# A change to a kernel

A Trainium2 kernel in raw Bass. Each change is traced through the code before it is run; then its result is given, and at the end why.

## The inputs

From the reference program:

~~~python
D_MODEL = 1024
BATCH = 1
SEQ = 256
DEPTH = 2
N_BRANCH = 4
MIX_W = D_MODEL // N_BRANCH
HEAD_DIM = 64
CONV_A_K = 31
NA_HEADS = MIX_W // HEAD_DIM
NA_ROWS = 8
NA_COLS = 16
GRID_W = 64
DIL_HEADS = MIX_W // HEAD_DIM
DIL_PAIRS = ((128, 1), (512, 4), (2048, 16))
SWA_Q_HEADS = MIX_W // HEAD_DIM
SWA_KV_HEADS = SWA_Q_HEADS // 2
SWA_WINDOW = 128
Q_BLOCK = 128
ROPE_THETA = 500000.0
ROPE_DIMS = HEAD_DIM // 4
D_FF = 2816
FFN_CONV_K = 3
EPS = 1e-6
NEG_INF = -1e30
IN_SIZES = (
    N_BRANCH * D_MODEL,
    2 * MIX_W,
    3 * NA_HEADS * HEAD_DIM,
    3 * DIL_HEADS * HEAD_DIM,
    SWA_Q_HEADS * HEAD_DIM,
    2 * SWA_KV_HEADS * HEAD_DIM,
)
N_IN = sum(IN_SIZES)
IN_SPLITS = [int(s) for s in np.cumsum(IN_SIZES)[:-1]]
DEPTH_2 = 1
CHUNK = 128
SSD_INNER = D_MODEL
SSD_HEADDIM = 64
SSD_HEADS = SSD_INNER // SSD_HEADDIM
SSD_GROUPS = 2
SSD_STATE = 128
SSD_CONV = 4
SSD_CONV_DIM = SSD_INNER + 2 * SSD_GROUPS * SSD_STATE
LRU_WIDTH = D_MODEL
LRU_BLOCKS = 4
def setup_inputs(seed=0):
    out = dict(first_inputs(seed))
    for name, value in second_inputs(seed + 1).items():
        if name != "x":
            out[name + "_2"] = value
    return out
def setup_inputs(seed=0):
    import zlib
    import numpy as np
    out = dict(_drawn_inputs(seed))
    spreads = {}
    factors = {'g_mix': 3.23,
     'gate_b': 8.0,
     'a_conv_b': 4.246,
     'a_ln_g': 3.628,
     'a_ln_b': 8.0,
     'na_qn': 8.0,
     'na_kn': 8.0,
     'na_rpb': 3.077,
     'dil_qn': 8.0,
     'dil_kn': 8.0,
     'swa_qn': 8.0,
     'swa_kn': 8.0,
     'swa_sink': 8.0,
     'ffn_conv_b': 4.457,
     'norm_mix_2': 3.556,
     'ssd_conv_b_2': 5.661,
     'ssd_norm_2': 29.068,
     'lru_conv_b_2': 8.386,
     'lru_b_a_2': 35.22,
     'lru_b_i_2': 50.322,
     'norm_ffn_2': 14.743,
     'ffn_conv_b_2': 21.062,
     'norm_final_2': 23.243,
     'ssd_d_2': 64.0}
    for name, (base, spread) in spreads.items():
        noise = np.random.default_rng([zlib.crc32(name.encode()), seed]).standard_normal(out[name].shape)
        drawn = base * np.exp(spread * noise) if base else spread * noise
        out[name] = __import__('jax').numpy.asarray(drawn.astype(out[name].dtype))
    for name, factor in factors.items():
        out[name] = (out[name] * factor).astype(out[name].dtype)
    return out
~~~

## The kernel

This version passes the check below. Parts that the changes do not touch are left out, as marked.

~~~python
from contextlib import ExitStack, contextmanager
import numpy as np
import concourse.bass as bass
from concourse import mybir
F32 = mybir.dt.float32
F32R = mybir.dt.float32r
ALU = mybir.AluOpType
ACT = mybir.ActivationFunctionType
AX = mybir.AxisListType.X
P = 128
T = 256
D = 1024
CH = D // P
# ... lines 14 to 16 left out
RING = 4
# ... lines 18 to 30 left out
LN_AT = 2
# ... lines 32 to 76 left out
        self.n, self.loops, self.n_loops, self.last = {}, [], 0, None
# ... lines 78 to 84 left out
    def skip(self, sem, k=1, role="wait"):
        self.n[(sem.name, role)] = self.n.get((sem.name, role), 0) + k * STEP.get(sem.name, 1)
    def next(self, sem, k=1, role="wait"):
        self.skip(sem, k, role)
        return self.value(sem, role)
    def inc(self, sem, k=1):
        self.skip(sem, k, "made")
        self.last = sem
        return k * STEP.get(sem.name, 1)
# ... lines 94 to 99 left out
        before = dict(self.n)
# ... lines 101 to 108 left out
def program(nc, t, per_trip, found, blocks=3):
    with ExitStack() as ctx:
        def sb(name, n, dt=F32):
            return ctx.enter_context(nc.sbuf_tensor(name, [P, n], dt))
        def signal(name, step=1):
            sem = ctx.enter_context(nc.semaphore(name))
            STEP[sem.name] = step
            return sem
        raw = [sb(f"raw{s}", D) for s in range(RING)]
        w_hi = [sb(f"w_hi{s}", D, F32R) for s in range(RING)]
        w_lo = [sb(f"w_lo{s}", D, F32R) for s in range(RING)]
        both = sb("both", 2 * CH * T, F32R)
        h_hi, h_lo = (both, 0), (both, 1)
# ... lines 122 to 125 left out
        common = sb("common", NK0)
# ... lines 127 to 132 left out
        A2R, _ = columns([("v", 2 * D), ("y", CH * T), ("p", 2 * W15)])
# ... lines 134 to 142 left out
        def a2(name, lo, n, parts=P, table=A2):
            lo = lo + table[name]
            return arena[0:parts, lo:lo + n] if isinstance(lo, int) else arena[0:parts, bass.ds(lo, n)]
        def ar(name, lo, n, parts=P):
            return a2(name, lo, n, parts, A2R)
        def c2(name, lo, n, parts=P):
            return a2("consts", K2[name] + lo, n, parts)
        def p2(name, lo=0, n=1, parts=P):
            lo = lo + P2[name]
            return prm[0:parts, lo:lo + n] if isinstance(lo, int) else prm[0:parts, bass.ds(lo, n)]
        def seg(h):
            return a2("seg", h % 8 * W15, W15) if h % 8 < 3 else c2("sel", (h % 8 - 3) * W15, W15)
        def ck(name, lo, n, parts=P):
# ... lines 156 to 168 left out
        def mixed_turned(g, pair, k, lo=0, n=T):
# ... lines 170 to 183 left out
        def bank(b, lo=0, n=512):
            return psum[:, b * 512 + lo:b * 512 + lo + n]
        def tok(buf, half, lo=0, n=D):
            return buf[:, half * D + lo:half * D + lo + n]
        def slot(s):
            return bank(4 + s, 0, T)
        def turned_chunk(c, lo=0, n=T):
# ... lines 191 to 196 left out
        def raw_chunk(c, slots, lo=0, n=T):
# ... lines 198 to 200 left out
        def merged_turned(pair, c, lo=0, n=T):
            return bank(4 + pair[c % 2], c // 2 % 2 * T + lo, n)
        result = arena[:, 2 * CH * T:3 * CH * T]
        ident, ones, ones256 = (common[:, K0[n]:K0[n] + P] for n in ("ident", "ones", "ones256"))
# ... lines 205 to 207 left out
        def chunk(buf, c, n=1):
            if isinstance(buf, tuple):
                return part_of(buf, c, 0, T)
            return buf[:, c * T:(c + n) * T] if isinstance(c, int) else buf[:, bass.ds(c * T, n * T)]
        raw_full = [signal(f"raw_full{s}", 16) for s in range(RING)]
        hi_ready, lo_ready = signal("hi_ready"), signal("lo_ready")
        unit_done = signal("unit_done")
        slot_free = signal("slot_free")
        act_free = signal("act_free")
        x_in = [signal(f"x_in{q}", 16) for q in range(4)]
        loaded, consts1_full = signal("loaded", 16), signal("consts1_full", 16)
# ... lines 219 to 224 stand in the diff
        vec, act_own = signal("vec"), signal("act_own")
        gate_done = signal("gate_done")
        acc_done = signal("acc_done")
        x_ready, sq_ready, stat_ready = signal("x_ready"), signal("sq_ready"), signal("stat_ready")
# ... lines 229 to 232 left out
        hhi_ready, hlo_ready = signal("hhi_ready"), signal("hlo_ready")
# ... lines 234 to 253 left out
        seg_ready, dec_ready, m_ready, yh_ready, ys_ready = (
            signal(n) for n in ("seg_ready", "dec_ready", "m_ready", "yh_ready", "ys_ready"))
# ... lines 256 to 264 left out
        total_units = t["units"].shape[0] - DEPTH * PAD1
        block = ctx.enter_context(nc.Block())
        @block.sync
        def _(sp):
            d = Desk(sp, "sp", per_trip, found)
# ... lines 270 to 276 stand in the diff
                sp.wait_ge(lo_ready, d.next(lo_ready))
                first, step, n = GROUP_UNITS[u // RING - 1]
                part = u % RING
                lo = part * D // RING
                if n == 2:
                    first, lo = first + part // 2, part % 2 * D // 2
                unit = t["units"][at + first:at + first + step * (n - 1) + 1:step, :, lo:lo + D // n].rearrange("u p c -> p u c")
                sp.dma_start(raw[s][:, :].rearrange("p (u c) -> p u c", u=n), unit).then_inc(raw_full[s], d.inc(raw_full[s]))
            def load_four(first, step, part, s):
                sp.wait_ge(hi_ready, d.next(hi_ready))
                sp.wait_ge(lo_ready, d.next(lo_ready))
                unit = t["units"][first:first + 3 * step + 1:step, :, part * T:(part + 1) * T].rearrange("u p c -> p u c")
                sp.dma_start(raw[s][:, :].rearrange("p (u c) -> p u c", u=4), unit).then_inc(raw_full[s], d.inc(raw_full[s]))
            def load_three_and_one(first, part, s):
                sp.wait_ge(hi_ready, d.next(hi_ready))
                sp.wait_ge(lo_ready, d.next(lo_ready))
                three = t["units"][first:first + 3, :, part * T:(part + 1) * T].rearrange("u p c -> p u c")
                sp.dma_start(raw[s][:, 0:3 * T].rearrange("p (u c) -> p u c", u=3), three).then_inc(raw_full[s], d.inc(raw_full[s]))
                sp.dma_start(raw[s][:, 3 * T:4 * T], t["units"][first + BRANCH_AT[3], :, part * T:(part + 1) * T])\
                    .then_inc(raw_full[s], d.inc(raw_full[s]))
            def load(index, s):
                sp.wait_ge(hi_ready, d.next(hi_ready))
                sp.wait_ge(lo_ready, d.next(lo_ready))
                unit = t["units"][index] if isinstance(index, int) else t["units"][bass.ds(index, 1)].rearrange("a p c -> p (a c)")
                sp.dma_start(raw[s][:, :], unit).then_inc(raw_full[s], d.inc(raw_full[s]))
            for s in range(RING):
                load_group(0, RING + s, s)
            sp.dma_start(ck("cos", 0, NK1 - K1["cos"]), t["consts1"][:, K1["cos"]:]).then_inc(consts1_full, d.inc(consts1_full))
            for layer in range(DEPTH):
                at = layer * (UNITS1 + PAD1)
                mixed = UNITS_BEFORE + 4 * CH
                done = 0 if layer else 2 * RING
# ... lines 309 to 338 left out
            def load_columns(first, k, s):
                sp.wait_ge(hi_ready, d.next(hi_ready))
                sp.wait_ge(lo_ready, d.next(lo_ready))
                at, lo = third + first + k // 8 * 8 + k // 4 % 2, k % 4 * T
                unit = t["units"][at:at + 7:2, :, lo:lo + T].rearrange("u p c -> p u c")
                sp.dma_start(raw[s][:, :].rearrange("p (u c) -> p u c", u=4), unit).then_inc(raw_full[s], d.inc(raw_full[s]))
# ... lines 345 to 353 left out
            for b in range(4):
                done = result_act if b % 2 else result_dve
                sp.wait_ge(done, d.next(done))
                sp.dma_start(t["out"].rearrange("(e c p) t -> p c e t", p=P, e=2)[:, b],
                             result.rearrange("p (e c t) -> p c e t", e=2, c=4)[:, b]).then_inc(stored, d.inc(stored))
            sp.wait_ge(stored, d.made(stored))
        @block.gpsimd
        def _(pool):
            d = Desk(pool, "pool", per_trip, found)
            def low(s):
                pool.wait_ge(hi_ready, d.next(hi_ready))
                pool.wait_ge(unit_done, d.next(unit_done, 1, "slot"))
# ... lines 366 to 375 stand in the diff
                    low(s)
            for s in range(total_units % RING):
                low(s)
        @block.scalar
        def _(act):
            d = Desk(act, "act", per_trip, found)
            units_hi = [0]
            def loads_of(u):
                k = u % UNITS1 - UNITS_BEFORE - 4 * CH
                branch = MIX_UNITS[k] if u < REAL and 0 <= k < 2 * CH else None
                return 1 if branch is None or MIX_ORDER[branch][1] else 2
            def high(n=1):
                for _ in range(n):
                    loads = 1 if d.loops else loads_of(d.n.get((hi_ready.name, "made"), 0))
                    if not d.loops and d.n.get((hi_ready.name, "made"), 0) >= total_units:
                        return
                    s = units_hi[0] % RING
                    units_hi[0] += 1
                    act.wait_ge(raw_full[s], d.next(raw_full[s], loads))
                    act.wait_ge(unit_done, d.next(unit_done, 1, "slot"))
                    act.activation(w_hi[s][:, :], raw[s][:, :], ACT.Copy).then_inc(hi_ready, d.inc(hi_ready))
            def root_mean_square(load):
                act.activation(small[:, 57:58], small[:, 60:61], ACT.Sqrt)
                for half in range(2):
                    for g in range(2):
                        done = act_own if g else part_ready
                        act.wait_ge(x_ready, d.next(x_ready))
                        act.activation(tok(arena, 2 + half, g * 512, 512), tok(x, half, g * 512, 512), ACT.Square,
                                       accum_out=small[:, 8 + 2 * half + g:9 + 2 * half + g]).then_inc(done, d.inc(done))
# ... lines 405 to 413 left out
            def norm(load, gain, ahead=0, new_params=False, beside=0):
# ... lines 415 to 418 left out
                for c in range(CH):
                    if c < 4:
                        act.wait_ge(turned, d.next(turned))
                    else:
                        act.wait_ge(hlo_ready, d.next(hlo_ready))
# ... lines 424 to 427 left out
            def copy_low(k):
                src, dst = low_part(k)
                act.activation(dst, src, ACT.Copy).then_inc(low_out, d.inc(low_out))
            def token_rows_out():
                act.wait_ge(factors, d.next(factors))
                act.activation(rstd[:, :], bank(2, 0, T), ACT.Copy).then_inc(rows_ready, d.inc(rows_ready))
            def late_norm(gain, spare, load=lambda: None):
# ... lines 435 to 441 left out
                for c in range(CH):
                    if c % 4 == 0:
                        act.wait_ge(turned, d.next(turned))
                    if c >= 2:
                        act.wait_ge(hlo_ready, d.next(hlo_ready))
# ... lines 447 to 466 left out
            def opening():
                act.wait_ge(mix_full, d.next(mix_full))
                for c in range(CH):
                    if c % 2 == 0:
# ... lines 471 to 477 stand in the diff
                        .then_inc(act_own, d.inc(act_own))
                act.wait_ge(act_own, d.made(act_own))
                act.activation(small[:, 6:8], small[:, 0:2], ACT.Sqrt, scale=1.0 / D, bias=small[:, 60:61]).then_inc(sd_ready, d.inc(sd_ready))
            def exps(p, h):
# ... lines 482 to 492 left out
            def turned_scores(h):
                act.wait_ge(pt_ready, d.next(pt_ready))
                act.activation(a1("pts", h * 512, 512), bank(2), ACT.Copy).then_inc(pts_ready, d.inc(pts_ready))
            def y_high(p):
# ... lines 497 to 505 stand in the diff
            for layer in range(DEPTH):
                def load_params1():
                    act.dma_start(prm[:, :], t["params1"][layer]).then_inc(params_full, d.inc(params_full))
                if layer:
                    late_norm(lambda c: mix_weight(layer, c), SPARE1, load_params1)
                else:
                    opening()
                act.dma_start(a1("bias", 0, 4 * 2 * T), t["bias1"][layer])\
                    .then_inc(bias_full, d.inc(bias_full))
                def save_gate_bias():
                    act.wait_ge(bias_turned, d.next(bias_turned))
                    act.activation(a1("sc", 0, P)[0:4 * CH], bank(0, 0, P)[0:4 * CH], ACT.Copy).then_inc(act_own, d.inc(act_own))
                    act.wait_ge(d.last, d.made(d.last))
                    act.dma_start(gate_rows1[layer].rearrange("(k x) -> k x", x=P), a1("sc", 0, P)[0:4 * CH]).then_inc(bias_saved, d.inc(bias_saved))
# ... lines 520 to 531 left out
                for k in range(2):
                    act.wait_ge(conv_scaled, d.next(conv_scaled))
                    act.activation(a1("sg", k * T, T), slot(k), ACT.Sigmoid).then_inc(sg_ready, d.inc(sg_ready))
# ... lines 535 to 537 left out
                def spread_gains():
                    act.wait_ge(gain_out, d.next(gain_out))
                    if layer == 0:
                        act.wait_ge(consts1_full, 16)
                        act.wait_ge(gain_out, d.next(gain_out))
                        act.activation(ck("hstat", 0, 4 * ROPE), bank(2, 6 * HD, 4 * ROPE), ACT.Copy).then_inc(act_own, d.inc(act_own))
# ... lines 544 to 570 left out
                def turned_tiles(b, j, n):
                    act.wait_ge(qt_ready, d.next(qt_ready))
                    act.activation(a1("qk", j * T, n * T), bank(b, 0, n * T), ACT.Copy).then_inc(qk_ready, d.inc(qk_ready))
# ... lines 574 to 604 left out
                for p in range(len(PIECES)):
# ... lines 606 to 617 left out
                    if p == LN_AT + 2:
                        act.wait_ge(var_ready, d.next(var_ready))
                        act.activation(rows[:, :], bank(3, 0, T), ACT.Copy).then_inc(var_out, d.inc(var_out))
# ... lines 621 to 631 left out
                    if not more:
# ... lines 633 to 637 left out
                        act.activation(chunk(y_hi, 0, 2), a1("sg", 0, 2 * T), ACT.Copy).then_inc(yhi_ready, d.inc(yhi_ready))
# ... lines 639 to 720 left out
            def next_slot():
                slots[0] += 1
                return (slots[0] - 1) % RING
# ... lines 724 to 844 left out
            for k in range(CH):
# ... lines 846 to 850 left out
                if 2 <= k < CH - 2:
                    act.wait_ge(yh_ready, d.next(yh_ready))
                    load_segments(k + 2)
            d.skip(yh_ready, CH - 4)
            for c in range(CH):
                act.activation(chunk(pre, (c + 2) % RING), slot(take()), ACT.Silu).then_inc(act_free, d.inc(act_free))
# ... lines 857 to 867 left out
            def gate_high(c):
                act.activation(a2("xdt", c * T, T), slot(take()), ACT.Silu).then_inc(act_free, d.inc(act_free))
# ... lines 870 to 884 left out
            def head_high(y):
                act.wait_ge(prod_ready, d.next(prod_ready))
                act.activation(chunk(y_hi, y), ar("y", y * T, T), ACT.Copy).then_inc(yhi2_ready, d.inc(yhi2_ready))
# ... lines 888 to 906 left out
            def merged_highs(first):
                pair = next_slot(), next_slot()
                act.wait_ge(mt_ready, d.next(mt_ready))
                for c in range(first, first + 4):
                    if c - first >= 2:
                        act.wait_ge(mlo_ready, d.next(mlo_ready))
                    act.activation(chunk(y_hi, CH + c), merged_turned(pair, c), ACT.Copy).then_inc(mhi_ready, d.inc(mhi_ready))
# ... lines 914 to 986 left out
        def _(pe):
            d = Desk(pe, "pe", per_trip, found)
            n_units, n_slots = [0], [0]
            def next_slot():
                s = n_slots[0] % RING
                n_slots[0] += 1
                return s
            def mm3(out, hi, lo, r_hi, r_lo, start, stop, **kw):
                pe.matmul(out, hi, r_hi, start=start, stop=False, **kw)
                pe.matmul(out, lo, r_hi, start=False, stop=False, **kw)
                return pe.matmul(out, hi, r_lo, start=False, stop=stop, **kw)
            def blocks_of(w, k):
                return w[:, k * P:(k + 1) * P]
            def unit():
                s = n_units[0] % RING
                n_units[0] += 1
                pe.wait_ge(lo_ready, d.next(lo_ready))
                return s
            def linear_unit(src_hi, src_lo, first=None, free=slot_free):
                s = unit()
                o = slot(next_slot())
                if free is not None:
                    pe.wait_ge(free, d.next(free))
                for c in range(CH):
                    if first is not None:
                        pe.wait_ge(first, d.next(first))
# ... lines 1013 to 1018 stand in the diff
                pe.wait_ge(slot_free, d.next(slot_free))
                for c in range(CH):
                    pe.matmul(bank(4 + k), blocks_of(w_hi[s], c), both[:, 2 * c * T:2 * (c + 1) * T], start=(c == 0), stop=False, skip_group_check=True)
                for c in range(CH):
                    last = pe.matmul(slot(k), blocks_of(w_lo[s], c), chunk(h_hi, c), start=False, stop=(c == CH - 1), skip_group_check=True)
                last.then_inc(unit_done, d.inc(unit_done))
            pair = []
            def value_part(part):
                s = unit()
                if part == 0:
                    pe.wait_ge(slot_free, d.next(slot_free, 2))
                    pair[:] = [next_slot(), next_slot()]
                for half in range(2):
                    for c in range(CH // 2):
                        at = part * (CH // 2) + c, half * P, P
                        last = mm3(slot(pair[half]), part_of(h_hi, *at), part_of(h_lo, *at),
                                   w_hi[s][:, c * T:(c + 1) * T], w_lo[s][:, c * T:(c + 1) * T],
# ... lines 1036 to 1067 left out
            def keep_warm(n):
                with d.loop(n // 8) as _:
                    for _ in range(8):
                        pe.matmul(bank(7, 0, T), zero[:, 0:P], zero[:, :], start=True, stop=True)
            def turn_norm():
                pe.wait_ge(slot_free, d.value(slot_free, "wait", -RING))
# ... lines 1074 to 1112 left out
            def last_two_turning(hi, lo, c, ready):
# ... lines 1114 to 1126 left out
                pe.wait_ge(slot_free, d.value(slot_free, "wait", -RING))
# ... lines 1128 to 1133 left out
            def last_two_feeding(hi, lo):
# ... lines 1135 to 1145 left out
                pe.wait_ge(slot_free, d.value(slot_free, "wait", -RING))
# ... lines 1147 to 1156 left out
            def by_high(c, products):
# ... lines 1158 to 1162 left out
                pe.wait_ge(hlo_ready, d.next(hlo_ready))
                for s, high_out, low_out in products:
                    pe.matmul(low_out, blocks_of(w_hi[s], c), chunk(h_lo, c), start=False, stop=False, skip_group_check=True)
            def conv_pair():
                pair = []
                for _ in range(2):
                    pair.append((unit(), next_slot()))
                    pe.wait_ge(slot_free, d.next(slot_free))
                outs = [slot(k) for _, k in pair]
                by_high(0, [(s, o, o) for (s, _), o in zip(pair, outs)])
                for c in range(1, CH):
                    pe.wait_ge(hlo_ready, d.next(hlo_ready))
# ... lines 1175 to 1182 left out
            def feed_forward(n):
                pair = []
                for _ in range(2):
                    pair.append((unit(), next_slot()))
                    pe.wait_ge(slot_free, d.next(slot_free))
                by_high(0, [(s, slot(k), bank(4 + k, T, T)) for s, k in pair])
                for c in range(1, CH):
                    pe.wait_ge(hlo_ready, d.next(hlo_ready))
# ... lines 1191 to 1205 left out
                with d.loop(n // RING - 1) as _:
# ... lines 1207 to 1211 left out
            keep_warm(16)
            pe.wait_ge(loaded, d.next(loaded))
            pe.sem_inc(unit_done, RING)
            for c in range(CH):
                if c % 2 == 0:
                    pe.wait_ge(x_in[c // 2], d.next(x_in[c // 2]))
                for half in range(2):
                    src = pre if c < 4 else arena
                    last = pe.transpose(bank(2 * half + c // 4, c % 4 * P, P),
                                        src[:, c % 4 * T + half * P:c % 4 * T + (half + 1) * P], ident)
# ... lines 1222 to 1237 stand in the diff
                d.skip(rows_ready)
                def group_unit(g, part):
                    s = unit()
                    if part == 0:
                        free = slot_free if g < 2 else act_free
                        pe.wait_ge(free, d.next(free, 2))
                        next_slot(), next_slot()
                    for half in range(2):
                        for c in range(2):
                            at = 2 * part + c, half * P, P
                            n = GROUP_UNITS[g][2]
                            hi, lo = (w[s].rearrange("p (u c x) -> p c u x", u=n, c=2)[:, c] for w in (w_hi, w_lo))
                            last = mm3(group_bank(g, half).rearrange("p (u x) -> p u x", u=n), part_of(h_hi, *at), part_of(h_lo, *at), hi, lo,
# ... lines 1251 to 1312 left out
                for p in range(len(PIECES)):
# ... lines 1314 to 1323 left out
                    if p in (LN_AT + 1, LN_AT + 2):
# ... lines 1325 to 1330 left out
                        done = mean_ready if p == LN_AT + 1 else var_ready
                        last.then_inc(done, d.inc(done))
# ... lines 1333 to 1343 left out
                def branch_unit(n):
                    s = unit()
                    pe.wait_ge(slot_free, d.next(slot_free, 2))
# ... lines 1347 to 1359 left out
                def turn_mixed(g):
                    pe.wait_ge(merged_ready, d.next(merged_ready))
                    pair = None
                    if g:
                        pe.wait_ge(slot_free, d.next(slot_free, 2))
# ... lines 1365 to 1481 left out
            def ssd_heads(k):
                b = 2 + k % 2
                if k >= 2:
                    pe.wait_ge(ys_ready, d.next(ys_ready))
                for h in (2 * k, 2 * k + 1):
                    lo = h % 2 * HD
                    pe.wait_ge(m_ready, d.next(m_ready))
                    pe.matmul(psum[lo:lo + HD, b * 512:b * 512 + T], a2("xdt", h * HD, HD), seg(h)[:, 0:T], start=True, stop=False)
                    last = pe.matmul(psum[lo:lo + HD, b * 512 + P:b * 512 + T], a2("xdt", D + h * HD, HD), seg(h)[:, T:W15], start=False, stop=True)
                last.then_inc(yh_ready, d.inc(yh_ready))
            for k in range(CH + 1):
                if k < CH:
# ... lines 1494 to 1500 stand in the diff
                for half in range(2):
                    last = pe.matmul(bank(0, half, 1), a2("seg", c % 4 * T + half * P, P), ones[:, 0:1],
                                     start=(c == 0 and half == 0), stop=(c == CH - 1 and half == 1), skip_group_check=True)
                return last
            for c in range(CH):
                if c:
                    linear_unit(h_hi, h_lo, free=slot_free if c < RING else act_free)
                if c in (1, 2):
                    pe.wait_ge(ys_ready, d.next(ys_ready))
# ... lines 1510 to 1567 left out
            def turn_merged(first):
                pe.wait_ge(slot_free, d.next(slot_free, 2))
# ... lines 1570 to 1598 left out
        def _(dve):
# ... lines 1600 to 1610 left out
            def norm(gain, new_params=False):
# ... lines 1612 to 1614 left out
                for c in range(CH):
                    dve.wait_ge(hhi_ready, d.next(hhi_ready))
                    dve.scalar_tensor_tensor(chunk(h_lo, c), turned_chunk(c), prm[:, gain + c:gain + c + 1], chunk(h_hi, c).bitcast(F32), ALU.mult, ALU.subtract)\
                        .then_inc(hlo_ready, d.inc(hlo_ready))
                d.skip(turned, 4)
            def residual():
                for q in range(4):
# ... lines 1622 to 1626 left out
                    dve.tensor_tensor(part, part, bank(q), ALU.add).then_inc(x_ready, d.inc(x_ready))
# ... lines 1628 to 1631 left out
            def add_low(k):
                dve.wait_ge(low_out, d.next(low_out))
                dve.tensor_tensor(slot(k), slot(k), low_part(k)[1], ALU.add).then_inc(vec, d.inc(vec))
            def scale_sum(k):
                dve.tensor_tensor(slot(k), slot(k), rstd[:, :], ALU.mult).then_inc(sum_ready, d.inc(sum_ready))
# ... lines 1637 to 1647 left out
            def free_slot(done):
                dve.wait_ge(done, d.made(done))
                dve.sem_inc(slot_free, d.inc(slot_free))
            def late_norm(gain, spare, root):
                def h_low(c):
                    dve.wait_ge(hhi_ready, d.next(hhi_ready))
                    dve.scalar_tensor_tensor(chunk(h_lo, c), raw_chunk(c, spare), gain(c), chunk(h_hi, c).bitcast(F32), ALU.mult, ALU.subtract)\
                        .then_inc(hlo_ready, d.inc(hlo_ready))
                def add(q):
                    part = tok(x, q // 2, q % 2 * 512, 512)
                    dve.tensor_tensor(part, part, bank(q), ALU.add).then_inc(x_ready, d.inc(x_ready))
# ... lines 1659 to 1662 left out
                dve.tensor_scalar(small[:, 3:4], small[:, 1:2], 1.0 / D, EPS, ALU.mult, ALU.add).then_inc(rest_ready, d.inc(rest_ready))
# ... lines 1664 to 1672 left out
            def product(b, up, gate, homes, freed):
# ... lines 1674 to 1681 left out
                if freed:
                    dve.wait_ge(flo_ready, d.made(flo_ready))
                    dve.sem_inc(slot_free, d.inc(slot_free, freed))
# ... lines 1685 to 1719 left out
            def weights(p, h):
                c = 16 * (p % 2) + 8 * h
                dve.wait_ge(exp_ready, d.next(exp_ready))
                if PIECES[p][0] >= SWA_TILE:
                    dve.tensor_tensor(small[:, c + 4:c + 6], small[:, c + 4:c + 6], small[:, c + 6:c + 8], ALU.add)\
# ... lines 1725 to 1730 left out
            def y_low(p):
                dve.wait_ge(yhi_ready, d.next(yhi_ready))
                cy = PIECES[p][4]
                dve.tensor_tensor(chunk(y_lo, cy), bank(3, T, T), chunk(y_hi, cy).bitcast(F32), ALU.subtract)\
                    .then_inc(ylo_ready, d.inc(ylo_ready))
            dve.memset(zero[:, :].bitcast(F32), 0.0).then_inc(vec, d.inc(vec))
            dve.memset(a1("u", 0, 2 * (T + TAPS - 1)), 0.0).then_inc(vec, d.inc(vec))
            dve.memset(small[:, 60:61], EPS).then_inc(init, d.inc(init))
            dve.sem_inc(slot_free, RING)
            for c in range(CH):
# ... lines 1741 to 1750 stand in the diff
                    dve.tensor_copy(tok(x, half, g * 512, 512), bank(2 * half + g)).then_inc(x_ready, d.inc(x_ready))
            dve.wait_ge(sd_ready, d.next(sd_ready))
            dve.reciprocal(small[:, 48:50], small[:, 6:8]).then_inc(root_rows, d.inc(root_rows))
            d.skip(slot_free, RING, "made")
            d.skip(unit_done, RING)
            for layer in range(DEPTH):
                if layer:
                    late_norm(lambda c: mix_weight(layer, c), SPARE1, 48)
                dve.wait_ge(rows_ready, d.next(rows_ready))
                for k in range(RING):
                    if k == 3:
                        dve.wait_ge(sg_ready, d.next(sg_ready, 2))
                        dve.sem_inc(slot_free, d.inc(slot_free, 2))
                    dve.wait_ge(unit_done, d.next(unit_done))
                    done = vec if k >= 2 else conv_scaled
                    dve.tensor_tensor(slot(k), slot(k), rstd[:, :], ALU.mult).then_inc(done, d.inc(done))
                dve.wait_ge(params_full, d.next(params_full))
                dve.wait_ge(vec, d.made(vec))
                for k in range(2):
                    lo = k * (T + TAPS - 1) + TAPS // 2
                    dve.tensor_tensor(a1("u", lo, T), slot(2 + k), a1("sg", k * T, T), ALU.mult)\
                        .then_inc(slot_free if k else vec, d.inc(slot_free if k else vec, 2 if k else 1))
                dve.wait_ge(slot_free, d.made(slot_free))
# ... lines 1774 to 1787 left out
                def rope(g):
# ... lines 1789 to 1804 left out
                    for half in range(2):
                        dve.wait_ge(vec, d.made(vec, 1))
                        dve.tensor_tensor(whole[half], whole[half], other[half], ALU.add).then_inc(vec, d.inc(vec))
# ... lines 1808 to 1815 left out
                def gate_sums(k):
# ... lines 1817 to 1823 left out
                    dve.sem_inc(slot_free, d.inc(slot_free, 2))
# ... lines 1825 to 1871 left out
                def mix(k):
# ... lines 1873 to 1877 left out
                    for half in range(2):
                        here = bank(4 + pair[half])
                        out = mixed_tokens(half, g * 512, 512) if first else here
                        dve.scalar_tensor_tensor(out, gate_home(k, half), 1.0, here, ALU.add, ALU.mult).then_inc(vec, d.inc(vec))
                    if not first:
                        for half in range(2):
                            dve.wait_ge(vec, d.made(vec, 1))
                            part = mixed_tokens(half, g * 512, 512)
                            done = merged_ready if half and k % 4 == 3 else vec
                            dve.tensor_tensor(part, part, bank(4 + pair[half]), ALU.add).then_inc(done, d.inc(done))
                    dve.wait_ge(d.last, d.made(d.last))
                    dve.sem_inc(slot_free, d.inc(slot_free, 2))
                def mixed_lows(g, pair):
# ... lines 1891 to 1894 left out
                    if g:
                        dve.wait_ge(mlo_ready, d.made(mlo_ready))
                        dve.sem_inc(slot_free, d.inc(slot_free, 2))
# ... lines 1898 to 1907 left out
                def ffn(j, b, first=False, last=False):
# ... lines 1909 to 1916 left out
                    def last_tap(k, dst, done):
                        dve.scalar_tensor_tensor(dst[:, 0:T - 1], slot(2 * b + k)[:, 1:T], at(k, 2), buf[k][:, 0:T - 1], ALU.mult, ALU.add)\
                            .then_inc(done, d.inc(done))
# ... lines 1920 to 1959 left out
            def next_slot():
                slots[0] += 1
                return (slots[0] - 1) % RING
# ... lines 1963 to 1972 left out
            def release(k=1):
                dve.wait_ge(slot_free, d.made(slot_free))
                dve.memset(small[:, 59:60], 0.0).then_inc(slot_free, d.inc(slot_free, k))
# ... lines 1976 to 1978 left out
            def softplus_argument():
                dve.wait_ge(turn_ready, d.next(turn_ready))
                dve.tensor_scalar(bank(3, 2 * HEADS, CH), p2("lam", 0, CH), -1.0, None, ALU.mult).then_inc(vec, d.inc(vec))
# ... lines 1982 to 1984 left out
                dve.scalar_tensor_tensor(soft, relu, -2.0, bank(3, 0, NSOFT), ALU.mult, ALU.add).then_inc(soft_in, d.inc(soft_in))
            def softplus_ratio():
                dve.wait_ge(soft_exp, d.next(soft_exp))
                dve.tensor_scalar(s_at, bank(2, 0, NSOFT), 2.0, None, ALU.add).then_inc(vec, d.inc(vec))
# ... lines 1989 to 1996 left out
            def softplus_series(first, last):
                for k in range(first, last - 2, -2):
                    dve.wait_ge(vec, d.made(vec))
                    dve.scalar_tensor_tensor(soft, soft, 1.0 / k, q_at, ALU.add, ALU.mult).then_inc(vec, d.inc(vec))
            def softplus_result():
                dve.wait_ge(vec, d.made(vec))
                dve.scalar_tensor_tensor(t_at, soft, 1.0, ratio, ALU.add, ALU.mult).then_inc(vec, d.inc(vec))
# ... lines 2004 to 2023 left out
                shifted_taps(a2("xbc", c * T, T), s, "ssd_conv", c, 5, 4, conv_done)
# ... lines 2025 to 2039 left out
            for b in range(4):
# ... lines 2041 to 2055 left out
                dve.tensor_copy(a2("qk", b * T, T), slot(s)).then_inc(slot_free, d.inc(slot_free))
# ... lines 2057 to 2062 left out
            for q in range(4):
                s = take()
                dve.tensor_copy(a2("qk", (RING + q) * T, T), slot(s)).then_inc(slot_free, d.inc(slot_free))
# ... lines 2066 to 2089 left out
            def free_gates():
                dve.wait_ge(act_out, d.next(act_out, 2))
                next_slot(), next_slot()
                dve.sem_inc(slot_free, d.inc(slot_free, 2))
            def gated_rows(g, pair, first=False, final=False):
                d.skip(unit_done, 4)
                dve.wait_ge(unit_done, d.next(unit_done, 4))
                for half in range(2):
                    here, done = bank(4 + pair[half]), branch_out if half else vec
                    out = merged_tokens(half, g * 512, 512) if first else here
                    dve.tensor_tensor(out, here, pre[:, half * 512:(half + 1) * 512], ALU.mult).then_inc(done, d.inc(done))
                if not first:
                    dve.wait_ge(vec, d.made(vec))
                    dve.wait_ge(branch_out, d.made(branch_out))
                    for half in range(2):
                        part, done = merged_tokens(half, g * 512, 512), merged_ready if half and final else vec
                        dve.tensor_tensor(part, part, bank(4 + pair[half]), ALU.add).then_inc(done, d.inc(done))
# ... lines 2107 to 2109 left out
                dve.sem_inc(slot_free, d.inc(slot_free, 2))
            def decay_arguments(k):
                dve.wait_ge(seg_full[k % 4], d.next(seg_full[k % 4], 2))
                for e in range(2):
                    h = 2 * k + e
                    for half in range(2):
                        dve.tensor_scalar(bank(e, half * T, T - half * P), seg(h)[:, half * P:T], a2("tab", (2 + half) * HEADS + h, 1), 0.0, ALU.subtract, ALU.min)\
# ... lines 2117 to 2122 left out
            for g in range(2):
                free_gates()
                if g:
                    dve.wait_ge(cbm_ready, d.made(cbm_ready))
                    decay_arguments(0)
                    masked(0)
# ... lines 2129 to 2145 stand in the diff
                        dve.tensor_copy(ar("v", half * D + (k - 1) * P, 2 * P), slot(next_slot()))\
                            .then_inc(slot_free, d.inc(slot_free))
            dve.wait_ge(ys_ready, d.made(ys_ready))
            for c in range(CH):
                d.skip(unit_done)
                next_slot()
                dve.wait_ge(act_free, d.next(act_free))
                dve.tensor_tensor(a2("xbc", c * T, T), a2("xbc", c * T, T), chunk(pre, (c + 2) % RING), ALU.mult)\
                    .then_inc(prod_ready, d.inc(prod_ready))
                dve.wait_ge(pm2_ready, d.next(pm2_ready))
                tmp = chunk(mixf, c % 2)
# ... lines 2157 to 2161 left out
                dve.tensor_tensor(a2("qk", c * T, T), a2("qk", c * T, T), tmp, ALU.add)\
# ... lines 2163 to 2182 left out
                        dve.scalar_tensor_tensor(a2("xbc", c * T, T), a2("xbc", c * T, T), p2("ssd_g", c), bank(0, 0, T), ALU.mult, ALU.mult)\
# ... lines 2184 to 2187 left out
                        dve.tensor_tensor(chunk(y_lo, CH + 2 * q, 2), a2("xbc", 2 * q * T, 2 * T), chunk(y_hi, CH + 2 * q, 2).bitcast(F32), ALU.subtract)\
# ... lines 2189 to 2226 left out
            dve.sem_inc(slot_free, d.inc(slot_free, RING))
# ... lines 2228 to 2263 left out
def constants():
    q = np.arange(T)
    common = np.zeros((P, NK0), np.float32)
# ... lines 2267 to 2313 left out
def block1_layout(a):
    units, params, bias = [], [], []
# ... lines 2316 to 2334 left out
        units.append(np.stack(lag2([(u,) for u in wb], wo)))
# ... lines 2336 to 2378 left out
def block2_layout(a):
    w = a["w_in_2"][0]
    o = np.cumsum([0, 1024, 1536, 16, 1024, 1024, 512, 512, 1024, 1024, 3072])
    z, xbc, dt, ly, lx, qk, v, g, gates = (cols(w, np.arange(lo, hi)) for lo, hi in (
# ... lines 2383 to 2392 left out
    units = [lx, dt, xbc, interleave(lru, qk[:4]), qk[4:], ly, gb[1], v, z, g, gb[0], gb[2], wo, ff]
# ... lines 2394 to 2412 left out
def kernel(**inputs):
# ... lines 2414 to 2416 left out
    units, params1, bias1 = block1_layout(a)
    units2, params2 = block2_layout(a)
    units += units2
    common, k1 = constants()
# ... lines 2421 to 2434 left out
~~~

## The check

Each version is built for the chip and then run in the instruction-level simulator with its race detector on. The run must end, and the outputs must be finite and agree with the reference within bounds. A version can fail by a data race, a semaphore race, a deadlock, NaN or inf, wrong values, a read of memory that it has not written, or a refusal by the build. The simulator fills memory that was never written with NaN and refuses most reads of bytes that still belong to an earlier tile.

## Change 1, to the kernel above

~~~diff
--- before.py
+++ after.py
@@ -219,6 +219,7 @@
         params_full = signal("params_full", 16)
         bias_full, gate_b_full = signal("bias_full", 16), signal("gate_b_full", 16)
         bias_turned, bias_saved = signal("bias_turned"), signal("bias_saved", 16)
+        first_hi, first_lo = signal("first_hi"), signal("first_lo")
         mix_full, conv_scaled = signal("mix_full", 16), signal("conv_scaled")
         gate_sum, tanh_ready = signal("gate_sum"), signal("tanh_ready")
         init = signal("init")
@@ -270,7 +271,9 @@
             for q in range(4):
                 sp.dma_start(chunk(pre if q < 2 else arena, 2 * (q % 2), 2).rearrange("p (c t) -> p c t", c=2),
                              t["x"].rearrange("(c p) t -> p c t", p=P)[:, 2 * q:2 * q + 2, :]).then_inc(x_in[q], d.inc(x_in[q]))
-            for s in range(RING):
+            for lo in (0, D // 2):
+                sp.dma_start(raw[0][:, lo:lo + D // 2], t["units"][RING // 2, :, lo:lo + D // 2]).then_inc(raw_full[0], d.inc(raw_full[0]))
+            for s in range(1, RING):
                 sp.dma_start(raw[s][:, :], t["units"][(s + RING // 2) % RING]).then_inc(raw_full[s], d.inc(raw_full[s]))
             def load_group(at, u, s):
                 sp.wait_ge(hi_ready, d.next(hi_ready))
@@ -366,10 +369,10 @@
                 pool.tensor_tensor(w_lo[s][:, 0:D // 2], raw[s][:, 0:D // 2], w_hi[s][:, 0:D // 2].bitcast(F32), ALU.subtract)
                 pool.tensor_tensor(w_lo[s][:, D // 2:D], raw[s][:, D // 2:D], w_hi[s][:, D // 2:D].bitcast(F32), ALU.subtract)\
                     .then_inc(lo_ready, d.inc(lo_ready))
-            d.skip(hi_ready)
-            d.skip(unit_done, 1, "slot")
-            pool.wait_ge(lo_ready, d.next(lo_ready))
-            for s in range(1, RING):
+            d.skip(hi_ready, 2)
+            d.skip(unit_done, 2, "slot")
+            pool.wait_ge(lo_ready, d.next(lo_ready, 2))
+            for s in range(2, RING):
                 low(s)
             with d.loop(total_units // RING - 1) as _:
                 for s in range(RING):
@@ -471,7 +474,12 @@
                         act.wait_ge(x_in[c // 2], d.next(x_in[c // 2]))
                     act.activation(chunk(h_hi, c), input_chunk(c), ACT.Copy, scale=mix_weight(0, c)).then_inc(hhi_ready, d.inc(hhi_ready))
                 d.skip(hlo_ready, CH)
-                high(RING)
+                units_hi[0] += 1
+                act.wait_ge(unit_done, d.next(unit_done, 1, "slot"))
+                for lo, done in ((0, first_hi), (D // 2, hi_ready)):
+                    act.wait_ge(raw_full[0], d.next(raw_full[0]))
+                    act.activation(w_hi[0][:, lo:lo + D // 2], raw[0][:, lo:lo + D // 2], ACT.Copy).then_inc(done, d.inc(done))
+                high(RING - 1)
                 for half in range(2):
                     act.wait_ge(x_ready, d.next(x_ready, 2))
                     act.activation(tok(arena, 2 + half), tok(x, half), ACT.Square, accum_out=small[:, half:half + 1])\
@@ -497,9 +505,9 @@
                 act.wait_ge(o_ready, d.next(o_ready))
                 act.activation(chunk(y_hi, PIECES[p][4]), bank(3, T, T), ACT.Copy).then_inc(yhi_ready, d.inc(yhi_ready))
             d.skip(unit_done, RING)
-            act.dma_start(common[:, :], t["common"]).then_inc(loaded, d.inc(loaded))
             act.dma_start(small[:, 32:32 + DEPTH * CH].rearrange("p (l c) -> p l c", l=DEPTH),
                           t["params1"][:, :, P1["g_mix"]:P1["g_mix"] + CH].rearrange("l p c -> p l c")).then_inc(mix_full, d.inc(mix_full))
+            act.dma_start(common[:, :], t["common"]).then_inc(loaded, d.inc(loaded))
             act.dma_start(prm[:, :], t["params1"][0]).then_inc(params_full, d.inc(params_full))
             act.wait_ge(init, d.next(init))
             act.activation(small[:, 57:58], small[:, 60:61], ACT.Sqrt)
@@ -1013,6 +1021,17 @@
                     last = mm3(o, blocks_of(w_hi[s], c), blocks_of(w_lo[s], c), chunk(src_hi, c), chunk(src_lo, c),
                                c == 0, c == CH - 1)
                 last.then_inc(unit_done, d.inc(unit_done))
+            def first_unit():
+                n_units[0] += 1
+                o = slot(next_slot())
+                pe.wait_ge(slot_free, d.next(slot_free))
+                pe.wait_ge(first_lo, d.next(first_lo))
+                for c in range(CH):
+                    if c == CH // 2:
+                        pe.wait_ge(lo_ready, d.next(lo_ready))
+                    pe.wait_ge(hlo_ready, d.next(hlo_ready))
+                    last = mm3(o, blocks_of(w_hi[0], c), blocks_of(w_lo[0], c), chunk(h_hi, c), chunk(h_lo, c), c == 0, c == CH - 1)
+                last.then_inc(unit_done, d.inc(unit_done))
             def up_unit():
                 s = unit()
                 k = next_slot()
@@ -1222,16 +1241,17 @@
                 if c in (3, 7):
                     last.then_inc(turned_in, d.inc(turned_in))
             d.skip(x_ready, 4)
-            keep_warm(32)
+            keep_warm(16)
             for layer in range(DEPTH):
                 if layer:
                     conv_pair()
                 else:
                     d.skip(hhi_ready, CH)
-                    linear_unit(h_hi, h_lo, hlo_ready)
+                    first_unit()
+                    linear_unit(h_hi, h_lo)
                     linear_unit(h_hi, h_lo)
                 spread_factors(48)
-                for _ in range(2):
+                for _ in range(2 if layer else 1):
                     linear_unit(h_hi, h_lo)
                 pe.wait_ge(params_full, d.next(params_full))
                 pe.wait_ge(rows_ready, d.next(rows_ready))
@@ -1494,7 +1514,8 @@
                     value_part(k % 2)
                 if k == CH:
                     linear_unit(h_hi, h_lo)
-                if k:
+                if k and k % 2 == 0:
+                    ssd_heads(k - 2)
                     ssd_heads(k - 1)
             def ssd_stat(c):
                 pe.wait_ge(sq_ready, d.next(sq_ready))
@@ -1741,10 +1762,12 @@
                 dve.wait_ge(hhi_ready, d.next(hhi_ready))
                 dve.scalar_tensor_tensor(chunk(h_lo, c), input_chunk(c), mix_weight(0, c), chunk(h_hi, c).bitcast(F32), ALU.mult, ALU.subtract)\
                     .then_inc(hlo_ready, d.inc(hlo_ready))
-            dve.wait_ge(hi_ready, d.next(hi_ready))
-            for lo in (0, D // 2):
-                last = dve.tensor_tensor(w_lo[0][:, lo:lo + D // 2], raw[0][:, lo:lo + D // 2], w_hi[0][:, lo:lo + D // 2].bitcast(F32), ALU.subtract)
-            last.then_inc(lo_ready, d.inc(lo_ready))
+            for s, lo, full, done in ((0, 0, first_hi, first_lo), (0, D // 2, hi_ready, lo_ready), (1, 0, hi_ready, None), (1, D // 2, None, lo_ready)):
+                if full is not None:
+                    dve.wait_ge(full, d.next(full))
+                last = dve.tensor_tensor(w_lo[s][:, lo:lo + D // 2], raw[s][:, lo:lo + D // 2], w_hi[s][:, lo:lo + D // 2].bitcast(F32), ALU.subtract)
+                if done is not None:
+                    last.then_inc(done, d.inc(done))
             dve.wait_ge(turned_in, d.next(turned_in, 2))
             for half in range(2):
                 for g in range(2):
@@ -2129,17 +2152,17 @@
                 gated_rows(g, (next_slot(), next_slot()), first=True)
             dve.wait_ge(slot_free, d.made(slot_free))
             for k in range(CH + 2):
-                if k >= 2:
-                    dve.wait_ge(yh_ready, d.next(yh_ready))
-                    c = k - 2
-                    dve.scalar_tensor_tensor(a2("xbc", c * T, T), a2("xbc", c * T, T), p2("ssd_d", c), bank(2 + c % 2, 0, T), ALU.mult, ALU.add)\
-                        .then_inc(ys_ready, d.inc(ys_ready))
                 if 2 <= k <= CH:
                     masked(k - 1)
                 if k + 1 < CH:
                     if k:
                         dve.wait_ge(dec_ready, d.value(dec_ready, "wait", -2))
                     decay_arguments(k + 1)
+                if k >= 2:
+                    dve.wait_ge(yh_ready, d.next(yh_ready))
+                    c = k - 2
+                    dve.scalar_tensor_tensor(a2("xbc", c * T, T), a2("xbc", c * T, T), p2("ssd_d", c), bank(2 + c % 2, 0, T), ALU.mult, ALU.add)\
+                        .then_inc(ys_ready, d.inc(ys_ready))
                 if k % 2 and k < CH:
                     dve.wait_ge(unit_done, d.next(unit_done, 2))
                     for half in range(2):
~~~

### Trace

1. Hunks in order.
- Signals: `first_hi` and `first_lo` are added.
- SP: the load of `raw[0]` is split into two half-width DMAs, both incrementing `raw_full[0]`; slots 1 to 3 stay single.
- Pool: two units are skipped instead of one, the wait on `lo_ready` is for 2, and `low` starts at slot 2.
- ACT `opening`: slot 0 is copied in two halves (`first_hi`, then `hi_ready`), followed by `high(RING - 1)`.
- ACT start: the small `mix_full` DMA goes before `common`.
- PE: new `first_unit`; `keep_warm(16)`; in layer 0 the third unit moves before `spread_factors`.
- PE SSD: `ssd_heads` is issued in pairs at even k.
- DVE start: low parts for slots 0 and 1.
- DVE SSD: the skip-term instruction moves after `masked` and `decay_arguments`.

2. Unit counts. Layer 0 formerly ran 2 units, spread, then 2. It now runs `first_unit` plus 2, spread, then 1, total 4. Layer 1 keeps `conv_pair` (2) and `range(2)`. `first_unit` advances `n_units` and `next_slot` once each, so slots 0, 1, 2, 3 are used in order. The third unit writes bank 6, while `spread_factors` is followed by a read of `bank(2, 0, T)`. The counts agree.

3. `hi_ready` and `lo_ready`. ACT makes `hi_ready` 1 after the second half of slot 0 and 2 after slot 1. DVE visits four tuples: (0,0) waits `first_hi` 1 and makes `first_lo` 1. (0,512) waits `hi_ready` 1 and makes `lo_ready` 1. (1,0) waits `hi_ready` 2, and (1,512) makes `lo_ready` 2. Pool waits for `lo_ready` 2 before it makes 3, so the two producers are ordered. SP's first ring load waits for `hi_ready` 1 and `lo_ready` 1, both after all reads of `raw[0]`. Pool's skips of 2 match slots 0 and 1. That handover is closed.

4. `first_unit` operands. `blocks_of(w_hi[0], c)` for c = 0..3 covers columns 0 to 511, written before `first_hi`, with the low half before `first_lo`. At c = 4 the wait on `lo_ready` 1 covers columns 512 to 1023; DVE took that step after `hi_ready` 1. The eight `hlo_ready` waits remain. PE never reads a half before its signal, provided `raw[0]` itself had landed.

5. Had it landed? SP issues two DMAs back to back with no wait between:
`for lo in (0, D // 2): sp.dma_start(raw[0][:, lo:lo + D // 2], ...).then_inc(raw_full[0], ...)`.
`signal(f"raw_full{s}", 16)` gives step 16, so the semaphore ends at 32. ACT's loop does `act.wait_ge(raw_full[0], d.next(raw_full[0]))`, so its first pass waits for 16 and its second for 32. The first wait is placed while both DMAs may be in flight.

6. Does anything order the two DMAs? Both sit on SP. The Trainium skill's DMA page states that completion is not FIFO per issuing engine, that a DMA's engines finish independently with one increment each, and that two in-flight DMAs sharing one semaphore let an intermediate threshold be filled by the later one's increments. Here value 16 can be, for instance, 12 engine increments from columns 0..511 and 4 from columns 512..1023. ACT would then read `raw[0][:, 0:512]` with four engines' partitions not landed. So different increments can meet the wait for 16, and the read behind it is not ordered with its write.

7. Could the printed code's other shared semaphores excuse this? `load_three_and_one` puts two DMAs on one `raw_full[s]`, but `high` waits with `loads` = 2, the full total. `seg_full[k % 4]` is waited with `next(..., 2)`. `stored` is waited at `d.made(stored)`. The four input chunk DMAs, which are consumed piecemeal, have four semaphores `x_in[q]`. None of these waits at a partial total with both DMAs in flight, so the new wait is different. Nothing between it and the DMAs closes the case: `unit_done` is made by `pe.sem_inc(unit_done, RING)` and says nothing of `raw[0]`.

8. Start order on ACT's queue. `mix_full` and `loaded` are separate semaphores, each with one load, so exchanging the DMAs changes only timing. `keep_warm(16)` makes 2 trips of 8 matmuls into bank 7, slot 3, which the fourth unit uses later on the same engine.

9. SSD pairs: does DVE ever wait for heads that PE has not reached? At DVE k = 2, `masked(1)` and `decay_arguments(3)` precede the wait for `yh_ready` 1. PE k = 2 issues heads group 0, needing `masked(0)`, then group 1, needing `masked(1)`. At DVE k = 3, `masked(2)` runs, then `decay_arguments(4)` needs the segment load that ACT issues after `yh_ready` 1, already met. PE k = 4 runs group 2 after `ys_ready` 1 and group 3 after `ys_ready` 2 and `masked(3)`, which DVE reaches at k = 4 before waiting for `yh_ready` 3. At the last, PE k = 8 runs groups 6 and 7; `masked(7)` stands at DVE k = 8 ahead of `yh_ready` 7. No cycle appears.

10. Value slots in that loop. DVE k = 3 waits for units of PE k = 2 and 3. PE k = 3 follows group 1, whose mask is made at DVE k = 2, so it arrives. PE k = 8's `linear_unit` needs one slot from earlier copies. ACT's `high` calls around its `yh_ready` waits are left out, so its lead there cannot be counted. Banks 2 and 3 are rewritten only after `ys_ready` for the group two back, so reads by the moved DVE instruction stay protected.

11. Weighing. The count, slot and head-pair changes hold as far as printed. The split `raw_full[0]` is a fault met at the opening: the wait for 16 is satisfiable by increments of either of two unordered DMAs, regardless of which schedule then runs. The unordered data read is its consequence, with stale values possible behind it. The forecast is that the detector names the semaphore first.

Verdict before the run: it fails with a semaphore race (chance of passing: 13 in 100).

### Result

The version failed with a semaphore race.

~~~text
SemaphoreRace: Activation (I-1077) waits for semaphore $100 raw_full0 >= 16, which can be met by SP (I-56) (incremented it to 16) and also by SP (I-57) (incremented it to 32): on hardware the wait may pass after either.
~~~

## Trying a fix

Steps 5 and 6 found this: I-1077 is ACT's first half-copy wait, `raw_full0` >= 16, and SP's I-56 and I-57 are the two half loads. Each half needs its own completion count; a semaphore for the first keeps the early start, which waiting for 32 would lose.

~~~diff
--- before.py
+++ after.py
@@ -221,4 +221,5 @@
         bias_turned, bias_saved = signal("bias_turned"), signal("bias_saved", 16)
         first_hi, first_lo = signal("first_hi"), signal("first_lo")
+        first_raw = signal("first_raw", 16)
         mix_full, conv_scaled = signal("mix_full", 16), signal("conv_scaled")
         gate_sum, tanh_ready = signal("gate_sum"), signal("tanh_ready")
@@ -272,6 +273,6 @@
                 sp.dma_start(chunk(pre if q < 2 else arena, 2 * (q % 2), 2).rearrange("p (c t) -> p c t", c=2),
                              t["x"].rearrange("(c p) t -> p c t", p=P)[:, 2 * q:2 * q + 2, :]).then_inc(x_in[q], d.inc(x_in[q]))
-            for lo in (0, D // 2):
-                sp.dma_start(raw[0][:, lo:lo + D // 2], t["units"][RING // 2, :, lo:lo + D // 2]).then_inc(raw_full[0], d.inc(raw_full[0]))
+            for lo, full in ((0, first_raw), (D // 2, raw_full[0])):
+                sp.dma_start(raw[0][:, lo:lo + D // 2], t["units"][RING // 2, :, lo:lo + D // 2]).then_inc(full, d.inc(full))
             for s in range(1, RING):
                 sp.dma_start(raw[s][:, :], t["units"][(s + RING // 2) % RING]).then_inc(raw_full[s], d.inc(raw_full[s]))
@@ -477,6 +478,6 @@
                 units_hi[0] += 1
                 act.wait_ge(unit_done, d.next(unit_done, 1, "slot"))
-                for lo, done in ((0, first_hi), (D // 2, hi_ready)):
-                    act.wait_ge(raw_full[0], d.next(raw_full[0]))
+                for lo, full, done in ((0, first_raw, first_hi), (D // 2, raw_full[0], hi_ready)):
+                    act.wait_ge(full, d.next(full))
                     act.activation(w_hi[0][:, lo:lo + D // 2], raw[0][:, lo:lo + D // 2], ACT.Copy).then_inc(done, d.inc(done))
                 high(RING - 1)
~~~

Each half has one DMA and one wait for 16, so neither can count the other's increments. `raw_full[0]` returns to one increment for the first unit, and its next load still follows `hi_ready` 1 and `lo_ready` 1. One more semaphore is used. The larger risk is a fault hidden until now, above all in the paired SSD heads, where ACT's `high` calls are not printed; the printed waits show no cycle, so a pass is likely. Chance of passing: 80 in 100.

The patched version passed the check.

The pass confirms that separate completion counts for the two halves of `raw[0]` remove the race; the patched version was not run on a chip. The patch cures the fault: ACT still copies the first half while the second may be in flight. It gives up no part of the change and costs one more semaphore. The other hunks passed only together with it, so none is proven alone. The printed code shows no second place to mend.

## Why change 1 failed

The Trainium skill's DMA page gives the rule: DMAs from one issuing engine need not complete in order, and two in flight on one semaphore can fill an intermediate count together. While both are in flight on a shared semaphore, no count of that semaphore below the total of both shows that a given one has landed. Before the change one DMA loaded the whole of `raw[0]`, and one wait covered its full count.

A chip could be harmed too. ACT could copy stale bytes of `raw[0][:, 0:512]` into `w_hi[0]`; the skill page reports such stale partitions observed on trn2. This kernel itself was not run on a chip.

The trace in hindsight. Steps 5 and 6 decided it and hold. Step 7 rightly set the other shared semaphores apart, since `high` waits with `loads` and `stored` is waited at its made total. The patched version keeps the rest of the change, so its pass answers, for the simulator, the doubts of steps 2 to 4 and 8 to 10: unit order, the `hi_ready` and `lo_ready` handover, the exchanged ACT DMAs and the paired `ssd_heads`. Step 10 left ACT's lead in `high` uncounted because its lines are left out; the pass shows no deadlock there. No second fault was named.

To carry over. When one DMA is split so that its consumer can start on the first part, check that each part waited for separately has its own semaphore, or that the later DMA is issued only after the earlier one's full count has been reached. A wait at a partial total while both DMAs are in flight does not prove that the awaited part has landed, even when one engine issued both.
